# A change to a kernel

A Trainium2 kernel in Tile for eight cores. Each change is traced through the code before it is run; then its result is given, and at the end why.

## The inputs

From the reference program:

~~~python
D_MODEL = 1024
BATCH = 1
SEQ = 512
DEPTH = 1
MIX_W = D_MODEL
RET_HEADS = 4
RET_V_W = MIX_W // 2
RET_VAL_DIM = RET_V_W // RET_HEADS
RET_KEY_DIM = RET_VAL_DIM // 2
RET_QK_W = RET_HEADS * RET_KEY_DIM
RET_CHUNK = 128
DIFF_HEADS = 4
DIFF_V_W = MIX_W - RET_V_W
DIFF_HEAD_DIM = DIFF_V_W // (2 * DIFF_HEADS)
DIFF_QK_W = DIFF_HEADS * 2 * DIFF_HEAD_DIM
Q_BLOCK = 128
IN_SIZES = (RET_QK_W, RET_QK_W, RET_V_W, RET_V_W, DIFF_QK_W, DIFF_QK_W, DIFF_V_W)
IN_W = sum(IN_SIZES)
REL_BUCKETS = 32
REL_MAX_DIST = 128
N_EXPERTS = 32
TOP_K = 4
D_FF = D_MODEL
SWIGLU_ALPHA = 1.702
SWIGLU_LIMIT = 7.0
MOE_BLOCK = 128
NORM_EPS = 1e-6
kernel_name = "hymba_style_retention_diffattn_moe_adaln"
_drawn_inputs = setup_float32
def setup_float32(seed: int = 0) -> dict:
    key = jax.random.key(0)
    ks = jax.random.split(key, 22)
    D, E, F = D_MODEL, N_EXPERTS, D_FF
    nrm = lambda k, shape, s: jax.random.normal(k, shape, jnp.float32) * s
    return {
        "x": nrm(ks[0], (BATCH, SEQ, D), 1.0),
        "c": nrm(ks[1], (BATCH, D), 1.0),
        "w_ada": nrm(ks[2], (DEPTH, D, 6 * D), 0.5 * D ** -0.5),
        "b_ada": nrm(ks[3], (DEPTH, 6 * D), 0.01),
        "norm1_w": 1.0 + nrm(ks[4], (DEPTH, D), 0.02),
        "w_in": nrm(ks[5], (DEPTH, D, IN_W), D ** -0.5),
        "lam_q1": nrm(ks[6], (DEPTH, DIFF_HEAD_DIM), 0.1),
        "lam_k1": nrm(ks[7], (DEPTH, DIFF_HEAD_DIM), 0.1),
        "lam_q2": nrm(ks[8], (DEPTH, DIFF_HEAD_DIM), 0.1),
        "lam_k2": nrm(ks[9], (DEPTH, DIFF_HEAD_DIM), 0.1),
        "subln_w": 1.0 + nrm(ks[10], (DEPTH, 2 * DIFF_HEAD_DIM), 0.02),
        "rel_bias": nrm(ks[11], (REL_BUCKETS, DIFF_HEADS), 0.5),
        "w_out": nrm(ks[12], (DEPTH, MIX_W, D), MIX_W ** -0.5),
        "norm2_w": 1.0 + nrm(ks[13], (DEPTH, D), 0.02),
        "w_router": nrm(ks[14], (DEPTH, D, E), D ** -0.5),
        "b_router": nrm(ks[15], (DEPTH, E), 0.01),
        "w1": nrm(ks[16], (DEPTH, E, D, 2 * F), D ** -0.5),
        "b1": nrm(ks[17], (DEPTH, E, 2 * F), 0.01),
        "w2": nrm(ks[18], (DEPTH, E, F, D), F ** -0.5),
        "b2": nrm(ks[19], (DEPTH, E, D), 0.01),
        "normf_w": 1.0 + nrm(ks[20], (D,), 0.02),
    }
def setup_float32(seed=0):
    import zlib
    import numpy as np
    out = dict(_drawn_inputs(seed))
    spreads = {}
    factors = {'b_ada': 3.231,
     'norm1_w': 6.033,
     'lam_q1': 200.0,
     'lam_k1': 4.813,
     'lam_q2': 3.669,
     'lam_k2': 8.0,
     'subln_w': 7.594,
     'norm2_w': 3.618,
     'b_router': 6.99,
     'b1': 8.0,
     'b2': 64.0,
     'normf_w': 24.526}
    for name, (base, spread) in spreads.items():
        noise = np.random.default_rng([zlib.crc32(name.encode()), seed]).standard_normal(out[name].shape)
        drawn = base * np.exp(spread * noise) if base else spread * noise
        out[name] = jnp.asarray(drawn.astype(out[name].dtype))
    for name, factor in factors.items():
        out[name] = (out[name] * factor).astype(out[name].dtype)
    return out
def setup_inputs():
    return {k: jnp.asarray(v).astype(jnp.bfloat16) for k, v in setup_float32(0).items()}
~~~

## The kernel

This version passes the check below.

~~~python
import math
import numpy as np
import ml_dtypes
import concourse.bass as bass
from concourse import mybir
AF = mybir.ActivationFunctionType
OP = mybir.AluOpType
AX = mybir.AxisListType
BF = mybir.dt.bfloat16
F32 = mybir.dt.float32
CORES = ("core_a", "core_b", "hbm")
GROUPS = [list(range(8))]
C = 96
EPS = 1e-6
NEG = -1.0e30
SHIFT = 1024.0
def input_shard_spec():
    return {
        "w1": (None, CORES, None, None),
        "b1": (None, CORES, None),
        "w2": (None, CORES, None, None),
        "b2": (None, CORES, None),
        "w_out": (None, None, CORES),
        "w_router": (None, None, None),
    }
def _bf(a):
    return np.ascontiguousarray(np.asarray(a, np.float32).astype(ml_dtypes.bfloat16))
def _tables():
    pos = np.arange(512, dtype=np.float64)
    inv = 1.0 / (10000.0 ** np.linspace(0.0, 1.0, 32))
    ang = pos[:, None] * np.repeat(inv, 2)[None, :]
    sin, cos = np.sin(ang).T, np.cos(ang).T
    rot = np.zeros((4, 128, 2, 512))
    for h in range(4):
        lg = math.log(1.0 - 2.0 ** (-5.0 - h))
        dq = np.exp((pos - 256.0) * lg)[None, :]
        dk = np.exp((256.0 - pos) * lg)[None, :] * 64 ** -0.5
        rot[h, :64, 0], rot[h, :64, 1] = cos * dq, sin * dq
        rot[h, 64:, 0], rot[h, 64:, 1] = cos * dk, sin * dk
    k, q = np.arange(128)[:, None], np.arange(128)[None, :]
    tri = (k <= q).astype(np.float64)
    one, zero = np.ones((128, 128)), np.zeros((128, 128))
    mask = np.stack([
        np.concatenate([tri, zero, tri, zero], 1),
        np.concatenate([one, tri, one, tri], 1),
    ])
    ident = np.eye(128)
    anti = np.eye(128)[::-1]
    R = np.zeros((64, 64))
    for i in range(32):
        R[2 * i + 1, 2 * i] = -1.0
        R[2 * i, 2 * i + 1] = 1.0
    I64, Z64 = np.eye(64), np.zeros((64, 64))
    perm = np.concatenate([
        np.concatenate([I64, Z64], 0), np.concatenate([R, Z64], 0),
        np.concatenate([Z64, I64], 0), np.concatenate([Z64, R], 0)], 1)
    ltri = (k < q).astype(np.float64)
    fold = np.zeros((128, 4, 64))
    for t in range(4):
        for r in range(8):
            for a in range(16):
                fold[r * 16 + a, t, 16 * t + a] = 1.0
    consts = np.concatenate([anti, perm, ltri, one, fold.reshape(128, 256)], 1)
    pick = np.zeros((8, 128, 4, 64))
    for p in range(8):
        for t in range(4):
            for a in range(16):
                pick[p, 16 * p + a, t, 16 * t + a] = 1.0
    n = np.arange(768)
    rel = 511 - n
    rp = np.maximum(rel, 0)
    large = 16 + (np.log(np.maximum(rp, 1).astype(np.float32) / np.float32(16)) / np.float32(math.log(8.0)) * np.float32(16)).astype(np.int32)
    bucket = np.where(rp < 16, rp, np.minimum(large, 31))
    oh = np.zeros((33, 768))
    oh[bucket[rel >= 0], np.nonzero(rel >= 0)[0]] = 1.0
    oh[32, rel < 0] = NEG
    return rot, mask, ident, consts, pick, oh
def kernel(tc, ins, outs):
    nc = tc.nc
    V, S, PE, G = nc.vector, nc.scalar, nc.tensor, nc.gpsimd
    rot_d, mask_d, ident_d, const_d, pick_d, oh_d = _tables()
    rot_d = nc.inline_tensor(_bf(rot_d), name="rot_tab")
    mask_d = nc.inline_tensor(_bf(mask_d), name="mask_tab")
    ident_d = nc.inline_tensor(_bf(ident_d), name="ident_tab")
    const_d = nc.inline_tensor(_bf(const_d), name="const_tab")
    pick_d = nc.inline_tensor(_bf(pick_d), name="pick_tab")
    oh_d = nc.inline_tensor(_bf(oh_d), name="oh_tab")
    iota_np = np.broadcast_to(np.arange(C, dtype=np.float32), (128, C))
    iota_d = nc.inline_tensor(_bf(iota_np), name="iota_tab")
    scratch = nc.dram_tensor("bias_line", [1, 768], BF)
    pid = nc.partition_id()
    half = pid % 2
    head = pid // 2
    x, w_in, w_ada = ins["x"], ins["w_in"], ins["w_ada"]
    w1, w2 = ins["w1"], ins["w2"]
    pools = []
    def open_pool(cm):
        p = cm.__enter__()
        pools.append(cm)
        return p
    def close_pool():
        pools.pop().__exit__(None, None, None)
    keep = open_pool(tc.sbuf_pool(name="keep", bufs=1))
    wp = open_pool(tc.sbuf_pool(name="wp", bufs=2))
    pp = open_pool(tc.psum_pool(name="pp", bufs=8))
    def P(shape, dt=F32):
        return pp.tile(shape, dt, tag="bank", name="bank")
    def K(shape, dt, name):
        return keep.tile(shape, dt, name=name)
    ctx_nc = nc.allow_non_contiguous_dma(reason="small column loads")
    ctx_nc.__enter__()
    ctx_lp = nc.allow_low_precision("bf16 intermediates")
    ctx_lp.__enter__()
    cst = K([128, 896], BF, "cst")
    ident = K([128, 128], BF, "ident")[:]
    pre = open_pool(tc.sbuf_pool(name="pre", bufs=1))
    def T(shape, dt, name):
        return pre.tile(shape, dt, name=name)
    def after(dma, inst):
        tc.add_manual_dep(dma.ins, inst.ins.name,
                          mybir.DependencyInfo(mybir.DependencyClass.Sync, mybir.DependencyReason.DATA),
                          reason="keep the DMA rings free for the exchange")
    SP = nc.sync
    vec = T([128, 128], BF, "vec")
    V.memset(vec[:], 0.0)
    wa1 = pre.tile([128, 8, 256], BF, tag="wlo", name="wa1")
    xt = pre.tile([128, 4, 1024], BF, tag="big8", name="xt")
    win = pre.tile([128, 8, 768], BF, tag="win", name="win")
    anti = cst[:, 0:128]
    Pq, Rq, Pk, Rk = (cst[:, 128 + 64 * i:192 + 64 * i] for i in range(4))
    ltri, ones = cst[:, 384:512], cst[:, 512:640]
    fold = cst[:, 640:896]
    rows = lambda ap, n: ap.rearrange("o (a b) -> (o a) b", b=128)
    kp = lambda ap: ap.rearrange("(k p) n -> p k n", p=128)
    cvec = T([8, 128], BF, "cvec")
    SP.dma_start(out=cvec[:], in_=rows(ins["c"][:, :], 8))
    SP.dma_start(out=ident, in_=ident_d[:, :])
    SP.dma_start(out=wa1[:], in_=kp(w_ada[0])[:, :, bass.ds(pid * 256, 256)])
    S.dma_start(out=vec[8:16, :], in_=rows(ins["norm1_w"][:, :], 8))
    S.dma_start(out=vec[16:24, :], in_=rows(ins["norm2_w"][:, :], 8))
    S.dma_start(out=vec[24:72, :], in_=rows(ins["b_ada"][:, :], 48))
    S.dma_start(out=vec[72:73, :], in_=ins["subln_w"][:, :])
    for t in range(4):
        SP.dma_start(out=xt[:, t, :], in_=x[0, t * 128:(t + 1) * 128, :])
    wv = kp(w_in[0])
    cols = [(256, head * 128 + 2048, 128), (128, head * 128 + 1536, 128),
            (0, head * 64, 64), (64, head * 64 + 256, 64), (384, head * 128 + 512, 128),
            (512, head * 128 + 2560, 128), (640, head * 128 + 1024, 128)]
    def load_win(dst, src, n):
        return SP.dma_start(out=win[:, :, dst:dst + n], in_=wv[:, :, bass.ds(src, n)])
    load_win(*cols[0])
    oh = T([33, 768], BF, "oh")
    rb = T([33, 1], BF, "rb")
    V.memset(rb[:], 1.0)
    G.dma_start(out=rb[0:32, :], in_=ins["rel_bias"][:, bass.ds(head, 1)])
    G.dma_start(out=oh[:], in_=oh_d[:, :])
    lamv = T([1, 4, 64], BF, "lamv")
    for i, n in enumerate(("lam_q1", "lam_k1", "lam_q2", "lam_k2")):
        G.dma_start(out=lamv[:, i, :], in_=ins[n][:, :])
    rot = pre.tile([128, 2, 512], BF, tag="rot", name="rot")
    msk = pre.tile([128, 512], BF, tag="msk", name="msk")
    wa2 = wp.tile([128, 8, 512], BF, tag="w1t", name="wa2")
    wo = T([128, 8, 128], BF, "wo")
    xo = T([128, 4, 128], BF, "xo")
    wr = T([128, 8, 32], BF, "wr")
    wro = T([128, 32], BF, "wro")
    br = T([1, 32], BF, "br")
    b1t = T([32, 256], BF, "b1t")
    iota = K([128, C], BF, "iota")
    pick = K([128, 256], BF, "pick")
    epsc = K([128, 1], F32, "epsc")
    V.memset(epsc[:], EPS)
    def rsqrt(dst, src):
        n = dst.shape[0]
        S.activation(dst, src, AF.Ln, bias=epsc[0:n, :])
        S.activation(dst, dst, AF.Exp, scale=-0.5)
    S.preload_act_table_set("natural_log_exp_and_others")
    ccp = P([128, 8], BF)
    PE.transpose(ccp[:], cvec[:], ident[0:8, 0:8])
    ccol = T([128, 8], F32, "ccol")
    V.tensor_copy(ccol[:], ccp[:])
    tc_ = T([128, 8], F32, "tc")
    V.tensor_scalar(tc_[:], ccol[:], -1.0, 80.0, OP.mult, OP.min)
    cond = T([128, 8], F32, "cond")
    cexp = S.activation(cond[:], tc_[:], AF.Exp)
    V.tensor_scalar(cond[:], cond[:], 1.0, None, OP.add)
    V.reciprocal(cond[:], cond[:])
    V.tensor_tensor(cond[:], cond[:], ccol[:], OP.mult)
    condb = T([128, 8, 2], BF, "condb")
    V.tensor_copy(condb[:, :, 0], cond[:])
    V.tensor_tensor(condb[:, :, 1], cond[:], condb[:, :, 0], OP.subtract)
    red = {}
    def matvec(w, nch, name):
        p = P([128, nch, 2])
        for c in range(nch):
            for k in range(8):
                PE.matmul(p[:, c, :], w[:, k, c * 128:(c + 1) * 128], condb[:, k, :], start=(k == 0), stop=(k == 7))
        o = T([128, nch], F32, name)
        red[name] = V.tensor_reduce(o[:], p[:], AX.X, OP.add)
        return o
    def gather(dst, src, stream, pattern="R p f -> S p R f", repeat=True):
        with tc.collective(replica_groups=GROUPS, shared_outs=[dst], sems=1, stream=stream) as cc:
            (recv,) = cc.sems
            kw = {"repeat": pattern} if repeat else {"rearrange": pattern}
            inc = cc.remote_dma_broadcast_einops(dst, src, remote_sem=recv, **kw)
            cc.wait_inc(recv, inc, acquire=[dst])
    m1 = matvec(wa1, 2, "m1")
    colp = P([128, 128], BF)
    PE.transpose(colp[:], vec[:], ident)
    col = K([128, 80], F32, "col")
    V.tensor_copy(col[:], colp[:, 0:80])
    n1c, n2c, bac, slc = col[:, 8:16], col[:, 16:24], col[:, 24:72], col[:, 72:73]
    M1 = T([128, 8, 2], F32, "M1")
    gather(M1[:], m1[:], "m1")
    mod1 = T([128, 16], F32, "mod1")
    V.tensor_tensor(mod1[:], M1[:].rearrange("p r c -> p (r c)"), bac[:, 0:16], OP.add)
    a1 = T([128, 8], F32, "a1")
    V.scalar_tensor_tensor(a1[:], mod1[:, 8:16], 1.0, n1c, OP.add, OP.mult)
    sh16 = T([128, 8], BF, "sh16")
    V.tensor_copy(sh16[:], mod1[:, 0:8])
    ebias = T([1, 768], BF, "ebias")
    for j in range(2):
        pe_ = P([1, 384])
        PE.matmul(pe_[:], rb[:], oh[:, j * 384:(j + 1) * 384], start=True, stop=True)
        V.tensor_copy(ebias[:, j * 384:(j + 1) * 384], pe_[:])
    SP.dma_start(out=scratch[:, :], in_=ebias[:])
    toep = T([128, 640], BF, "toep")
    sap = scratch[:, :]
    SP.dma_start(out=toep[:], in_=bass.AP(sap.tensor, 0, [[1, 128], [1, 640]]))
    dq = []
    def paced(d, gap=2, dep=None):
        if len(dq) >= gap:
            after(d, dq[-gap])
        if dep is not None:
            after(d, dep)
        dq.append(d)
    paced(load_win(*cols[1]), dep=red["m1"])
    paced(load_win(*cols[2]))
    paced(load_win(*cols[3]))
    paced(SP.dma_start(out=rot[:], in_=rot_d[bass.ds(head, 1), :, :, :].rearrange("o p a b -> (o p) a b")), 3)
    paced(SP.dma_start(out=cst[:], in_=const_d[:, :]), 3)
    for c in cols[4:]:
        paced(load_win(*c), 3)
    paced(SP.dma_start(out=msk[:], in_=mask_d[bass.ds(half, 1), :, :].rearrange("o p a -> (o p) a")), 3)
    paced(SP.dma_start(out=wa2[:], in_=kp(w_ada[0])[:, :, bass.ds(pid * 512 + 2048, 512)]))
    SP.dma_start(out=b1t[:], in_=ins["b1"][0].rearrange("e (c f) -> (e c) f", f=256))
    SP.dma_start(out=br[:], in_=ins["b_router"][:, :])
    SP.dma_start(out=wro[:], in_=ins["w_router"][0, bass.ds(pid * 128, 128), :])
    SP.dma_start(out=iota[:], in_=iota_d[:, :])
    SP.dma_start(out=pick[:], in_=pick_d[bass.ds(pid, 1), :, :, :].rearrange("o p a b -> (o p) (a b)"))
    paced(SP.dma_start(out=wo[:], in_=kp(ins["w_out"][0])))
    paced(SP.dma_start(out=xo[:], in_=x[0].rearrange("(t p) d -> p t d", p=128)[:, :, bass.ds(pid * 128, 128)]))
    paced(SP.dma_start(out=wr[:], in_=kp(ins["w_router"][0])))
    W1, W2 = [], []
    def alloc_expert(pool):
        W1.append(pool.tile([128, 8, 2048], BF, name="w1t"))
        W2.append(pool.tile([128, 8, 1024], BF, name="w2t"))
    def load_expert(e, lo=0, hi=12, dep=None, dst=None):
        for j in range(lo, hi):
            w, src = ((dst or (W1[e], W2[e]))[j // 8], (w1, w2)[j // 8])
            step = 1 if j < 8 else 2
            k0 = (j % 8) * step
            d = SP.dma_start(out=w[:, k0:k0 + step, :], in_=kp(src[0, e])[:, k0:k0 + step, :])
            paced(d, 2, dep)
    alloc_expert(wp)
    load_expert(0)
    junk = pre.tile([128, 1024], BF, tag="rotr", name="junk")
    ss1 = T([128, 4], F32, "ss1")
    rs1 = T([128, 4], F32, "rs1")
    rm1 = T([128, 4], F32, "rm1")
    for t in range(4):
        sq = S.activation(junk[:], xt[:, t, :], AF.Square, scale=1.0 / 32.0, accum_out=ss1[:, t:t + 1])
        tc.add_manual_dep(sq.ins, cexp.ins.name,
                          mybir.DependencyInfo(mybir.DependencyClass.NoSync, mybir.DependencyReason.DATA),
                          reason="conditioning first")
    xT = T([128, 8, 512], BF, "xT")
    xps = [P([128, 2, 512], BF) for _ in range(4)]
    for t in range(4):
        for k in range(8):
            PE.transpose(xps[k // 2][:, k % 2, t * 128:(t + 1) * 128], xt[:, t, k * 128:(k + 1) * 128], ident)
    for i in range(4):
        if i % 2 == 0:
            V.tensor_copy(xT[:, 2 * i:2 * i + 2, :], xps[i][:])
        else:
            S.copy(xT[:, 2 * i:2 * i + 2, :], xps[i][:])
    S.activation(rm1[:], ss1[:], AF.Ln, bias=epsc[:])
    S.activation(rs1[:], rm1[:], AF.Exp, scale=-0.5)
    S.activation(rm1[:], rm1[:], AF.Exp, scale=0.5)
    identf = T([128, 128], F32, "identf")
    V.tensor_copy(identf[:], ident)
    onesff = pre.tile([128, 128], F32, tag="of", name="onesff")
    V.memset(onesff[:], 1.0)
    dgr = pre.tile([128, 4, 128], F32, tag="dgr", name="dgr")
    dgm = T([128, 4, 128], BF, "dgm")
    onesb = T([128, 1], BF, "onesb")
    V.memset(onesb[:], 1.0)
    for t in range(4):
        V.tensor_scalar(dgr[:, t, :], identf[:], rs1[:, t:t + 1], None, OP.mult)
        V.tensor_scalar(dgm[:, t, :], ident, rm1[:, t:t + 1], None, OP.mult)
    prb = P([128, 512])
    PE.matmul(prb[:], onesff[:], dgr[:], start=True, stop=True)
    rb512 = T([128, 512], F32, "rb512")
    S.copy(rb512[:], prb[:])
    prm = P([1, 512])
    PE.matmul(prm[:], onesb[:], dgm[:], start=True, stop=True)
    rmrow = T([1, 512], BF, "rmrow")
    S.copy(rmrow[:], prm[:])
    rotr = pre.tile([128, 2, 512], F32, tag="rotr", name="rotr")
    for i in range(2):
        G.tensor_tensor(rotr[:, i, :], rot[:, i, :], rb512[:], OP.mult)
    rso = T([128, 2], F32, "rso")
    V.tensor_copy(rso[:], rs1[:].rearrange("p (s h) -> p s h", s=2)[:, :, bass.ds(half, 1)].rearrange("p s o -> p (s o)"))
    wlo = pre.tile([128, 8, 256], BF, tag="wlo", name="wlo")
    wsc = pre.tile([128, 8, 768], BF, tag="wsc", name="wsc")
    for c0 in (256, 128):
        c1 = c0 + 128
        for k in range(8):
            V.tensor_scalar(wsc[:, k, c0:c1], win[:, k, c0:c1], a1[:, k:k + 1], None, OP.mult)
            V.scalar_tensor_tensor(wlo[:, k, c0 - 128:c1 - 128], win[:, k, c0:c1], a1[:, k:k + 1], wsc[:, k, c0:c1], OP.mult, OP.subtract)
    for k in range(8):
        S.mul(wsc[:, k, 0:128], win[:, k, 0:128], a1[:, k:k + 1])
    for k in range(8):
        if k % 2:
            V.tensor_scalar(wsc[:, k, 384:768], win[:, k, 384:768], a1[:, k:k + 1], None, OP.mult)
        else:
            S.mul(wsc[:, k, 384:768], win[:, k, 384:768], a1[:, k:k + 1])
    xsv = xT[:].rearrange("p k (s h q) -> p k s h q", s=2, h=2)
    def own(ap4):
        return ap4[:, :, bass.ds(half, 1), :].rearrange("p s o q -> p s (o q)")
    def own_row(ap2):
        return own(ap2.rearrange("p (s h q) -> p s h q", s=2, h=2))
    pkd = P([128, 512])
    for k in range(8):
        PE.matmul(pkd[:], wsc[:, k, 256:384], xT[:, k, :], start=(k == 0), stop=False)
        PE.matmul(pkd[:], wlo[:, k, 128:256], xT[:, k, :], start=False, stop=(k == 7))
    kd = pre.tile([128, 512], F32, tag="kd", name="kd")
    V.scalar_tensor_tensor(kd[:], pkd[:], 0.125, rb512[:], OP.mult, OP.mult)
    pca = P([1, 256])
    for k in range(8):
        PE.matmul(pca[:], sh16[:, k:k + 1], win[:, k, 0:256], start=(k == 0), stop=(k == 7))
    crw = T([1, 256], BF, "crw")
    V.tensor_copy(crw[:], pca[:])
    pqd = P([128, 2, 128])
    for k in range(8):
        PE.matmul(pqd[:], wsc[:, k, 128:256], own(xsv[:, k]), start=(k == 0), stop=False)
        PE.matmul(pqd[:], wlo[:, k, 0:128], own(xsv[:, k]), start=False, stop=False)
    PE.matmul(pqd[:], crw[:, 128:256], own_row(rmrow[:]), start=False, stop=True)
    qd = T([128, 2, 128], F32, "qd")
    V.tensor_tensor(qd[:], pqd[:], own_row(rb512[:]), OP.mult)
    m2 = matvec(wa2, 4, "m2")
    M2 = T([128, 8, 4], F32, "M2")
    gather(M2[:], m2[:], "m2")
    mod2 = T([128, 32], F32, "mod2")
    pqk = P([128, 512])
    for k in range(8):
        PE.matmul(pqk[:], wsc[:, k, 0:128], xT[:, k, :], start=(k == 0), stop=False)
    PE.matmul(pqk[:], crw[:, 0:128], rmrow[:], start=False, stop=True)
    t12 = pre.tile([128, 2, 512], BF, tag="t12", name="t12")
    for i in range(2):
        V.tensor_tensor(t12[:, i, :], pqk[:], rotr[:, i, :], OP.mult)
    pcv = P([128, 384])
    for k in range(8):
        PE.matmul(pcv[:], sh16[:, k:k + 1].to_broadcast([128, 128]), win[:, k, 384:768], start=(k == 0), stop=(k == 7))
    cvg = T([128, 384], F32, "cvg")
    S.copy(cvg[:], pcv[:])
    tv = t12[:].rearrange("p i (s h q) -> p i s h q", s=2, h=2)
    pqr = P([64, 2, 128])
    PE.matmul(pqr[:], Pq, own(tv[:, 0]), start=True, stop=False)
    PE.matmul(pqr[:], Rq, own(tv[:, 1]), start=False, stop=True)
    pkr = P([64, 512])
    PE.matmul(pkr[:], Pk, t12[:, 0, :], start=True, stop=False)
    PE.matmul(pkr[:], Rk, t12[:, 1, :], start=False, stop=True)
    qr = T([64, 2, 128], BF, "qr")
    kr = T([64, 512], BF, "kr")
    V.tensor_copy(qr[:], pqr[:])
    S.copy(kr[:], pkr[:])
    lp = T([1, 2, 64], F32, "lp")
    ls = T([1, 2], F32, "ls")
    for i in range(2):
        V.tensor_tensor(lp[:, i, :], lamv[:, 2 * i, :], lamv[:, 2 * i + 1, :], OP.mult)
    V.tensor_reduce(ls[:], lp[:], AX.X, OP.add)
    le = T([1, 2], F32, "le")
    S.activation(le[:], ls[:], AF.Exp)
    nl = T([1, 1], F32, "nl")
    V.scalar_tensor_tensor(nl[:], le[:, 1:2], -(0.8 - 0.6), le[:, 0:1], OP.add, OP.subtract)
    onesf = T([1, 128], F32, "onesf")
    V.memset(onesf[:], 1.0)
    pl = P([128, 1])
    PE.matmul(pl[:], onesf[:], nl[:], start=True, stop=True)
    nlam = T([128, 1], F32, "nlam")
    V.tensor_copy(nlam[:], pl[:])
    mxs = T([128, 2, 2], F32, "mxs")
    sms = T([128, 2, 2], F32, "sms")
    cfs = T([128, 2, 2], F32, "cfs")
    prs = {}
    for s in (1, 0):
        nk = 256 if s == 0 else 512
        boff = (128 - half * 128) + (256 if s == 0 else 0)
        prs[s] = T([128, 2, nk], BF, f"pr{s}")
        for m in range(2):
            ps_ = P([128, nk])
            PE.matmul(ps_[:], anti, toep[:, bass.ds(boff, nk)], start=True, stop=False)
            PE.matmul(ps_[:], qd[m * 64:(m + 1) * 64, s, :], kd[m * 64:(m + 1) * 64, 0:nk], start=False, stop=True)
            V.tensor_reduce(mxs[:, s, m:m + 1], ps_[:], AX.X, OP.max, negate=True)
            S.activation(prs[s][:, m, :], ps_[:], AF.Exp, bias=mxs[:, s, m:m + 1], accum_out=sms[:, s, m:m + 1])
        V.reciprocal(cfs[:, s, :], sms[:, s, :])
        V.tensor_tensor(cfs[:, s, 1:2], cfs[:, s, 1:2], nlam[:], OP.mult)
    vn = T([128, 4, 256], BF, "vn")
    for tp in range(2):
        pv = P([128, 2, 256])
        for j in range(2):
            t = 2 * tp + j
            for k in range(8):
                PE.matmul(pv[:, j, :], xT[:, k, t * 128:(t + 1) * 128], wsc[:, k, 384:640], start=(k == 0), stop=(k == 7))
            V.scalar_tensor_tensor(vn[:, t, :], pv[:, j, :], rs1[:, t:t + 1], cvg[:, 0:256], OP.mult, OP.add)
    pg = P([128, 2, 128])
    for s in range(2):
        for k in range(8):
            PE.matmul(pg[:, s, :], xT[:, k, bass.ds(half * 128 + 256 * s, 128)], wsc[:, k, 640:768], start=(k == 0), stop=(k == 7))
    tg = T([128, 2, 128], F32, "tg")
    zg = T([128, 2, 128], F32, "zg")
    for s in range(2):
        V.scalar_tensor_tensor(zg[:, s, :], pg[:, s, :], rso[:, s:s + 1], cvg[:, 256:384], OP.mult, OP.add)
    V.tensor_scalar(zg[:], zg[:], -40.0, None, OP.max)
    S.activation(tg[:], zg[:], AF.Exp, scale=-1.0)
    S.activation(tg[:], tg[:], AF.Ln, bias=1.0)
    S.activation(tg[:], tg[:], AF.Exp, scale=-1.0)
    sg = zg
    V.tensor_tensor(sg[:], tg[:], zg[:], OP.mult)
    yT = T([128, 4, 128], BF, "yT")
    sT = pre.tile([128, 4, 256], BF, tag="dgr", name="sT")
    for jt in range(4):
        p = P([128, 256])
        n0 = 0 if jt < 2 else 1
        PE.matmul(p[:, n0 * 128:256], kr[:, jt * 128:(jt + 1) * 128], qr[:, n0:2, :], start=True, stop=True)
        mcol = jt * 128
        V.tensor_tensor(sT[:, jt, n0 * 128:n0 * 128 + 128], p[:, n0 * 128:n0 * 128 + 128], msk[:, mcol:mcol + 128], OP.mult)
        if jt < 2:
            S.copy(sT[:, jt, 128:256], p[:, 128:256])
    pyr = P([128, 2, 128])
    for s in range(2):
        nj = 2 if s == 0 else 4
        for jt in range(nj):
            PE.matmul(pyr[:, s, :], sT[:, jt, s * 128:(s + 1) * 128], vn[:, jt, 0:128], start=(jt == 0), stop=(jt == nj - 1))
    ssr = T([128, 4], F32, "ssr")
    rsr = T([128, 4], F32, "rsr")
    junk2 = pre.tile([128, 128], F32, tag="of", name="junk2")
    yn = T([128, 4, 128], BF, "yn")
    for s in range(2):
        S.activation(junk2[:], pyr[:, s, :], AF.Square, scale=128 ** -0.5, accum_out=ssr[:, s:s + 1])
    rsqrt(rsr[:, 0:2], ssr[:, 0:2])
    for s in range(2):
        V.scalar_tensor_tensor(yn[:, s, :], pyr[:, s, :], rsr[:, s:s + 1], sg[:, s, :], OP.mult, OP.mult)
    dg = T([128, 2, 2, 128], BF, "dg")
    pyd = P([128, 2, 128])
    for s in (1, 0):
        nk = 256 if s == 0 else 512
        pr = prs[s]
        for m in range(2):
            V.tensor_scalar(dg[:, s, m, :], ident, cfs[:, s, m:m + 1], None, OP.mult)
        nj = nk // 128
        pa = P([128, nj, 128])
        for jt in range(nj):
            for m in range(2):
                PE.matmul(pa[:, jt, :], pr[:, m, jt * 128:(jt + 1) * 128], dg[:, s, m, :], start=(m == 0), stop=(m == 1))
        aT = T([128, nj, 128], BF, f"aT{s}")
        if s == 1:
            V.tensor_copy(aT[:], pa[:])
        else:
            S.copy(aT[:], pa[:])
        for jt in range(nj):
            PE.matmul(pyd[:, s, :], aT[:, jt, :], vn[:, jt, 128:256], start=(jt == 0), stop=(jt == nj - 1))
        S.activation(junk2[:], pyd[:, s, :], AF.Square, scale=128 ** -0.5, accum_out=ssr[:, 2 + s:3 + s])
        rsqrt(rsr[:, 2 + s:3 + s], ssr[:, 2 + s:3 + s])
        V.tensor_scalar(yn[:, 2 + s, :], pyd[:, s, :], rsr[:, 2 + s:3 + s], None, OP.mult)
    sl2 = T([128, 1], F32, "sl2")
    V.tensor_scalar(sl2[:], slc, 1.0 - (0.8 - 0.6), None, OP.mult)
    pyt = P([128, 4, 128], BF)
    for i in range(4):
        PE.transpose(pyt[:, i, :], yn[:, i, :], ident)
    S.copy(yT[:, 0:2, :], pyt[:, 0:2, :])
    V.tensor_scalar(yT[:, 2:4, :], pyt[:, 2:4, :], sl2[:], None, OP.mult)
    Yall = pre.tile([128, 8, 512], BF, tag="big8", name="Yall")
    gather(Yall[:], yT[:].rearrange("p a b -> p (a b)"), "y")
    V.tensor_tensor(mod2[:], M2[:].rearrange("p r c -> p (r c)"), bac[:, 16:48], OP.add)
    g1c, sh2c, sc2c, g2c = mod2[:, 0:8], mod2[:, 8:16], mod2[:, 16:24], mod2[:, 24:32]
    shf = K([128, 8], F32, "shf")
    V.tensor_copy(shf[:], sh2c)
    a2 = K([128, 8], F32, "a2")
    V.scalar_tensor_tensor(a2[:], sc2c, 1.0, n2c, OP.add, OP.mult)
    dgt = T([128, 128], BF, "dgt")
    V.tensor_scalar(dgt[:], ident, mod2[:, bass.ds(pid, 1)], None, OP.mult)
    pg1 = P([128, 128])
    PE.matmul(pg1[:], ones, dgt[:], start=True, stop=True)
    g1b = T([128, 128], F32, "g1b")
    V.tensor_copy(g1b[:], pg1[:])
    wog = wo
    for k in range(8):
        G.tensor_tensor(wog[:, k, :], wo[:, k, :], g1b[:], OP.mult)
    g2b = K([128, 1024], F32, "g2b")
    dg2 = pre.tile([128, 8, 128], BF, tag="kd", name="dg2")
    for k in range(8):
        G.tensor_scalar(dg2[:, k, :], ident, g2c[:, k:k + 1], None, OP.mult)
    for j in range(2):
        pg2 = P([128, 512])
        PE.matmul(pg2[:], ones, dg2[:, 4 * j:4 * j + 4, :], start=True, stop=True)
        S.copy(g2b[:, j * 512:(j + 1) * 512], pg2[:])
    a2o = T([128, 1], F32, "a2o")
    V.tensor_copy(a2o[:], a2[:, bass.ds(pid, 1)])
    ar = T([128, 32], F32, "ar")
    V.tensor_scalar(ar[:], wro[:], a2o[:], None, OP.mult)
    sh2b = T([128, 8], BF, "sh2b")
    V.tensor_copy(sh2b[:], sh2c)
    pc = P([1, 32])
    for k in range(8):
        PE.matmul(pc[:], sh2b[:, k:k + 1], wr[:, k, :], start=(k == 0), stop=(k == 7))
    crow = T([1, 32], F32, "crow")
    V.tensor_tensor(crow[:], pc[:], br[:], OP.add)
    pcb = P([128, 32])
    PE.matmul(pcb[:], onesf[:], crow[:], start=True, stop=True)
    cb = T([128, 32], F32, "cb")
    V.tensor_copy(cb[:], pcb[:])
    b1g = K([128, 32], F32, "b1g")
    b1l = K([128, 32], F32, "b1l")
    for i, dst in enumerate((b1g, b1l)):
        pb = P([128, 32], BF)
        PE.transpose(pb[:], b1t[:, i:256:2], ident[0:32, 0:32])
        if i == 0:
            V.tensor_copy(dst[:], pb[:])
        else:
            V.tensor_scalar(dst[:], pb[:], 0.5, 0.5, OP.mult, OP.add)
    alloc_expert(wp)
    px1T = P([128, 2, 2, 128])
    for hf in range(2):
        first = True
        for ty in range(2):
            for hd in range(4):
                PE.matmul(px1T[:, :, hf, :], wog[:, ty * 4 + hd, :],
                          Yall[:, hd * 2 + hf, ty * 256:(ty + 1) * 256].rearrange("p (s q) -> p s q", s=2),
                          start=first, stop=False)
                first = False
        for s in range(2):
            PE.matmul(px1T[:, s, hf, :], xo[:, 2 * s + hf, :], ident, start=False, stop=(s == 1))
    load_expert(1)
    x1T = pre.tile([128, 512], F32, tag="t12", name="x1T")
    V.tensor_copy(x1T[:], px1T[:].rearrange("p s h q -> p (s h q)"))
    px1 = P([128, 4, 128])
    for t in range(4):
        s, hf = t // 2, t % 2
        for ty in range(2):
            for hd in range(4):
                PE.matmul(px1[:, t, :], Yall[:, hd * 2 + hf, ty * 256 + s * 128:ty * 256 + s * 128 + 128],
                          wog[:, ty * 4 + hd, :], start=(ty == 0 and hd == 0), stop=False)
        PE.matmul(px1[:, t, :], ident, xo[:, t, :], start=False, stop=True)
    pay1 = T([128, 4, 33], F32, "pay1")
    for t in range(4):
        S.activation(junk2[:], px1[:, t, :], AF.Square, scale=1.0 / 32.0, accum_out=pay1[:, t, 32:33])
    pay2 = pre.tile([128, 512], BF, tag="msk", name="pay2")
    S.copy(pay2[:], px1[:].rearrange("p t q -> p (t q)"))
    plg = P([128, 4, 32])
    for t in range(4):
        PE.matmul(plg[:, t, :], x1T[:, t * 128:(t + 1) * 128], ar[:], start=True, stop=True)
    V.tensor_copy(pay1[:, :, 0:32], plg[:])
    St = pre.tile([128, 8, 132], F32, tag="win", name="St")
    Xall = K([128, 8, 4, 128], BF, "Xall")
    gather(St[:], pay1[:].rearrange("p a b -> p (a b)"), "st")
    gather(Xall[:].rearrange("p r t q -> p r (t q)"), pay2[:], "x1")
    minus = T([128, 16], BF, "minus")
    V.memset(minus[:], -SHIFT / 128.0)
    lg = T([128, 4, 33], F32, "lg")
    V.tensor_reduce(lg[:].rearrange("p a b -> p (a b)"), St[:].rearrange("p r f -> p f r"), AX.X, OP.add)
    rs2 = K([128, 4], F32, "rs2")
    rsqrt(rs2[:], lg[:, :, 32])
    l = T([128, 4, 32], F32, "l")
    V.tensor_tensor(l[:], lg[:, :, 0:32], rs2[:].unsqueeze(2).to_broadcast([128, 4, 32]), OP.mult)
    V.tensor_tensor(l[:], l[:], cb[:].unsqueeze(1).to_broadcast([128, 4, 32]), OP.add)
    mx = T([128, 4, 8], F32, "mx")
    for t in range(4):
        V.max(mx[:, t, :], l[:, t, :])
    lo = T([128, 4, 8], F32, "lo")
    V.tensor_copy(lo[:, :, 0:4], mx[:, :, 0:4])
    V.tensor_copy(lo[:, :, 4:8], l[:, :, bass.ds(pid * 4, 4)])
    maskf = K([128, 4, 4], F32, "maskf")
    V.tensor_tensor(maskf[:], lo[:, :, 4:8], mx[:, :, 3:4].to_broadcast([128, 4, 4]), OP.is_ge)
    maskb = K([128, 4, 4], BF, "maskb")
    V.tensor_copy(maskb[:], maskf[:])
    ppos = P([128, 4, 4])
    PE.matmul(ppos[:].rearrange("p a b -> p (a b)"), ones, minus[:], start=True, stop=False)
    PE.matmul(ppos[:], ltri, maskb[:], start=False, stop=False)
    for d in range(1, 4):
        PE.matmul(ppos[:, d:4, :], ones, maskb[:, 0:4 - d, :], start=False, stop=(d == 3))
    val = K([128, 4, 4], F32, "val")
    V.scalar_tensor_tensor(val[:], maskf[:], SHIFT, ppos[:], OP.mult, OP.add)
    sel = K([128, 4, 4, C], BF, "sel")
    for e in range(4):
        for t in range(4):
            V.tensor_scalar(sel[:, t, e, :], iota[:], val[:, t, e:e + 1], rs2[:, t:t + 1], OP.is_equal, OP.mult)
    ld = T([128, 4, 8], F32, "ld")
    V.tensor_tensor(ld[:], lo[:], mx[:, :, 0:1].to_broadcast([128, 4, 8]), OP.subtract)
    ex = T([128, 4, 8], F32, "ex")
    S.activation(ex[:], ld[:], AF.Exp)
    se = T([128, 4], F32, "se")
    V.tensor_reduce(se[:], ex[:, :, 0:4], AX.X, OP.add)
    V.reciprocal(se[:], se[:])
    gt = K([128, 4, 4], F32, "gt")
    V.tensor_tensor(gt[:], ex[:, :, 4:8], maskf[:], OP.mult)
    V.tensor_tensor(gt[:], gt[:], se[:].unsqueeze(2).to_broadcast([128, 4, 4]), OP.mult)
    tc.keep_in_program_order(S.preload_act_table_set("exp_and_others"))
    close_pool()
    mo = open_pool(tc.sbuf_pool(name="mo", bufs=1))
    def M(shape, dt, name):
        return mo.tile(shape, dt, name=name)
    alloc_expert(mo)
    load_expert(2)
    alloc_expert(wp)
    load_expert(3)
    Xg = M([128, 8, 4, C], BF, "Xg")
    def dispatch(ep):
        es = slice(2 * ep, 2 * ep + 2)
        for kk in range(4):
            pgx = P([128, 2, 2, C])
            for i in range(2):
                for t in range(4):
                    PE.matmul(pgx[:, i], Xall[:, 2 * kk + i, t, :], sel[:, t, es, :], start=(t == 0), stop=(t == 3))
            for i in range(2):
                k = 2 * kk + i
                if i == 0:
                    V.tensor_scalar(Xg[:, k, es], pgx[:, i], a2[:, k:k + 1], shf[:, k:k + 1], OP.mult, OP.add)
                else:
                    S.activation(Xg[:, k, es], pgx[:, i], AF.Identity, scale=a2[:, k:k + 1], bias=shf[:, k:k + 1])
    dispatch(0)
    selg = M([128, 4, 4, C + 1], BF, "selg")
    GT = M([C + 1, 4, 512], BF, "GT")
    Y = M([C + 1, 4, 1024], BF, "Y")
    V.tensor_copy(selg[:, :, :, C:C + 1], gt[:].unsqueeze(3))
    for e in range(4):
        for t in range(4):
            G.tensor_scalar(selg[:, t, e, 0:C], iota[:], val[:, t, e:e + 1], gt[:, t, e:e + 1], OP.is_equal, OP.mult)
    nfb = M([32, 1024], BF, "nfb")
    SP.dma_start(out=nfb[:], in_=ins["normf_w"][:].unsqueeze(0).to_broadcast([32, 1024]))
    SP.dma_start(out=Y[C:C + 1, :, :], in_=ins["b2"][:, :, :])
    for e in range(4):
        G.tensor_tensor(Y[C:C + 1, e, :], Y[C:C + 1, e, :], g2b[C:C + 1, :], OP.mult)
    work = open_pool(tc.sbuf_pool(name="work", bufs=2))
    for e in range(4):
        hg = work.tile([128, 8, C], BF, name="hg")
        hl = work.tile([128, 8, C], BF, name="hl")
        th = work.tile([128, 8, C], BF, name="th")
        act = work.tile([128, 8, C], BF, name="act")
        for cb4 in range(2):
            if e == 0 and cb4 == 1:
                dispatch(1)
            pgl, pln = P([128, 4, C]), P([128, 4, C])
            for c4 in range(4):
                c = cb4 * 4 + c4
                for i, pt in enumerate((pgl, pln)):
                    for k in range(8):
                        PE.matmul(pt[:, c4, :], W1[e][:, k, c * 256 + i:c * 256 + 256:2], Xg[:, k, e, :], start=(k == 0), stop=(k == 7))
            sl = slice(cb4 * 4, cb4 * 4 + 4)
            V.tensor_tensor(hg[:, sl, :], pgl[:], b1g[:, e * 8 + cb4 * 4:e * 8 + cb4 * 4 + 4].unsqueeze(2).to_broadcast([128, 4, C]), OP.add)
            for c4 in range(4):
                c = cb4 * 4 + c4
                S.activation(hl[:, c, :], pln[:, c4, :], AF.Identity, scale=0.5, bias=b1l[:, e * 8 + c:e * 8 + c + 1])
            V.tensor_scalar(hg[:, sl, :], hg[:, sl, :], 7.0, None, OP.min)
            S.activation(th[:, sl, :], hg[:, sl, :], AF.Tanh, scale=0.851)
            V.tensor_scalar(hl[:, sl, :], hl[:, sl, :], -3.0, 4.0, OP.max, OP.min)
            V.scalar_tensor_tensor(th[:, sl, :], th[:, sl, :], 1.0, hg[:, sl, :], OP.add, OP.mult)
            V.tensor_tensor(act[:, sl, :], th[:, sl, :], hl[:, sl, :], OP.mult)
        for dh in range(2):
            py = P([C, 512])
            for c in range(8):
                PE.matmul(py[:], act[:, c, :], W2[e][:, c, dh * 512:(dh + 1) * 512], start=(c == 0), stop=(c == 7))
            V.tensor_tensor(Y[0:C, e, dh * 512:(dh + 1) * 512], py[:], g2b[0:C, dh * 512:(dh + 1) * 512], OP.mult)
        pgt = P([C + 1, 512], BF)
        for t in range(4):
            PE.transpose(pgt[:, t * 128:(t + 1) * 128], selg[:, t, e, :], ident)
        S.copy(GT[:, e, :], pgt[:])
    tc.keep_in_program_order(S.preload_act_table_set("natural_log_exp_and_others"))
    ex2 = wp.tile([128, 2, 4, 1024], BF, tag="w2t", name="ex2")
    pay3, rec = ex2[:, 0], ex2[:, 1]
    allf = wp.tile([32, 2, 8, 1024], BF, tag="w1t", name="allf")
    ov = outs[0][0].rearrange("(t r a) d -> t a r d", t=4, r=8)
    flat = lambda ap: ap.rearrange("p t d -> p (t d)")
    fcol = lambda tab, t, pc: tab[:, t * 64 + 32 * pc:t * 64 + 32 * pc + 32]
    pzs = {}
    for pc in range(2):
        ts = (2 * pc, 2 * pc + 1)
        pzs[pc] = [P([32, 512]) for _ in range(2)]
        for dh in range(2):
            for t in ts:
                PE.matmul(pzs[pc][dh][:], fcol(pick, t, pc), Xall[:, dh * 4:dh * 4 + 4, t, :], start=(t == ts[0]), stop=False)
    for pc in range(2):
        for t in (2 * pc, 2 * pc + 1):
            for dh in range(2):
                po = P([128, 512])
                for e in range(4):
                    PE.matmul(po[:], GT[:, e, t * 128:(t + 1) * 128], Y[:, e, dh * 512:(dh + 1) * 512], start=(e == 0), stop=(e == 3))
                if dh == 0:
                    V.tensor_copy(pay3[:, t, 0:512], po[:])
                else:
                    S.copy(pay3[:, t, 512:1024], po[:])
        gather(flat(rec[:, 2 * pc:2 * pc + 2, :]), flat(pay3[:, 2 * pc:2 * pc + 2, :]), f"rs{pc}", "R (S a) f -> S (R a) f", repeat=False)
    junk3 = M([32, 512], F32, "junk3")
    for pc in range(2):
        ts = (2 * pc, 2 * pc + 1)
        fss = M([32, 2], F32, f"fss{pc}")
        fs = M([32, 1], F32, f"fs{pc}")
        fin = M([32, 1024], BF, f"fin{pc}")
        pz = pzs[pc]
        for dh in range(2):
            for t in ts:
                PE.matmul(pz[dh][:], fcol(fold, t, pc), rec[:, t, dh * 512:(dh + 1) * 512], start=False, stop=(t == ts[1]))
        for dh in range(2):
            S.activation(junk3[:], pz[dh][:], AF.Square, scale=1.0 / 32.0, accum_out=fss[:, dh:dh + 1])
        V.tensor_tensor(fs[:], fss[:, 0:1], fss[:, 1:2], OP.add)
        rsqrt(fs[:], fs[:])
        for dh in range(2):
            V.scalar_tensor_tensor(fin[:, dh * 512:(dh + 1) * 512], pz[dh][:], fs[:], nfb[:, dh * 512:(dh + 1) * 512], OP.mult, OP.mult)
        gather(allf[:, pc], fin[:], f"fin{pc}")
        for t in ts:
            SP.dma_start(out=ov[t], in_=allf[16 * (t % 2):16 * (t % 2) + 16, pc, :, :])
    while pools:
        close_pool()
    ctx_lp.__exit__(None, None, None)
    ctx_nc.__exit__(None, None, None)
~~~

## The check

Each version is built for the chip and then run in the instruction-level simulator with its race detector on. The run must end, and the outputs must be finite and agree with the reference within bounds. A version can fail by a data race, a semaphore race, a deadlock, NaN or inf, wrong values, a read of memory that it has not written, or a refusal by the build. The simulator fills memory that was never written with NaN and refuses most reads of bytes that still belong to an earlier tile. Tile gives a tile its slot at its first write; tiles of one tag take their slots in the order in which the code first writes them, while other ready work may be reordered; a deadlock over slots is found when the kernel is built. The race detector takes semaphore waits and drains, with what follows from them, as order. Queue order serves between TensorE's matmuls and transposes, except in the row-tile case below; on another engine it does not order a compute instruction's write after an earlier compute instruction's read, whatever the distance. It also counts as data races, when nothing orders them, two engines on one PSUM bank and 32-partition quadrant, reads included; two matmuls from different row tiles of one tiling mode into one bank and quadrant; and two Pool instructions in which different Q7 cores both read or both write the same 16 partitions, the cores being counted from each operand's start partition. A wait on an engine's compute instruction covers its earlier compute instructions. Most reads of SBUF or PSUM bytes last written under another tensor's name are refused, padding included.

## Change 1, to the kernel above

~~~diff
--- before.py
+++ after.py
@@ -120,6 +120,10 @@
         tc.add_manual_dep(dma.ins, inst.ins.name,
                           mybir.DependencyInfo(mybir.DependencyClass.Sync, mybir.DependencyReason.DATA),
                           reason="keep the DMA rings free for the exchange")
+    def behind(op, inst):
+        tc.add_manual_dep(op.ins, inst.ins.name,
+                          mybir.DependencyInfo(mybir.DependencyClass.NoSync, mybir.DependencyReason.DATA),
+                          reason="queue order")
     SP = nc.sync
     vec = T([128, 128], BF, "vec")
     V.memset(vec[:], 0.0)
@@ -135,12 +139,13 @@
     cvec = T([8, 128], BF, "cvec")
     SP.dma_start(out=cvec[:], in_=rows(ins["c"][:, :], 8))
     SP.dma_start(out=ident, in_=ident_d[:, :])
-    SP.dma_start(out=wa1[:], in_=kp(w_ada[0])[:, :, bass.ds(pid * 256, 256)])
     S.dma_start(out=vec[8:16, :], in_=rows(ins["norm1_w"][:, :], 8))
     S.dma_start(out=vec[16:24, :], in_=rows(ins["norm2_w"][:, :], 8))
     S.dma_start(out=vec[24:72, :], in_=rows(ins["b_ada"][:, :], 48))
     S.dma_start(out=vec[72:73, :], in_=ins["subln_w"][:, :])
     for t in range(4):
+        if t == 2:
+            SP.dma_start(out=wa1[:], in_=kp(w_ada[0])[:, :, bass.ds(pid * 256, 256)])
         SP.dma_start(out=xt[:, t, :], in_=x[0, t * 128:(t + 1) * 128, :])
     wv = kp(w_in[0])
     cols = [(256, head * 128 + 2048, 128), (128, head * 128 + 1536, 128),
@@ -188,14 +193,15 @@
     V.tensor_tensor(cond[:], cond[:], ccol[:], OP.mult)
     condb = T([128, 8, 2], BF, "condb")
     V.tensor_copy(condb[:, :, 0], cond[:])
-    V.tensor_tensor(condb[:, :, 1], cond[:], condb[:, :, 0], OP.subtract)
-    red = {}
+    last_cond = V.tensor_tensor(condb[:, :, 1], cond[:], condb[:, :, 0], OP.subtract)
+    red = {"cond": last_cond}
     def matvec(w, nch, name):
         p = P([128, nch, 2])
         for c in range(nch):
             for k in range(8):
                 PE.matmul(p[:, c, :], w[:, k, c * 128:(c + 1) * 128], condb[:, k, :], start=(k == 0), stop=(k == 7))
         o = T([128, nch], F32, name)
+        red[name + "c"] = red.get("cond")
         red[name] = V.tensor_reduce(o[:], p[:], AX.X, OP.add)
         return o
     def gather(dst, src, stream, pattern="R p f -> S p R f", repeat=True):
@@ -215,7 +221,7 @@
     mod1 = T([128, 16], F32, "mod1")
     V.tensor_tensor(mod1[:], M1[:].rearrange("p r c -> p (r c)"), bac[:, 0:16], OP.add)
     a1 = T([128, 8], F32, "a1")
-    V.scalar_tensor_tensor(a1[:], mod1[:, 8:16], 1.0, n1c, OP.add, OP.mult)
+    got_a1 = V.scalar_tensor_tensor(a1[:], mod1[:, 8:16], 1.0, n1c, OP.add, OP.mult)
     sh16 = T([128, 8], BF, "sh16")
     V.tensor_copy(sh16[:], mod1[:, 0:8])
     ebias = T([1, 768], BF, "ebias")
@@ -234,7 +240,7 @@
         if dep is not None:
             after(d, dep)
         dq.append(d)
-    paced(load_win(*cols[1]), dep=red["m1"])
+    paced(load_win(*cols[1]), dep=red["m1c"])
     paced(load_win(*cols[2]))
     paced(load_win(*cols[3]))
     paced(SP.dma_start(out=rot[:], in_=rot_d[bass.ds(head, 1), :, :, :].rearrange("o p a b -> (o p) a b")), 3)
@@ -255,24 +261,22 @@
     def alloc_expert(pool):
         W1.append(pool.tile([128, 8, 2048], BF, name="w1t"))
         W2.append(pool.tile([128, 8, 1024], BF, name="w2t"))
-    def load_expert(e, lo=0, hi=12, dep=None, dst=None):
+    def load_expert(e, gap, lo=0, hi=12, dep=None, dst=None):
         for j in range(lo, hi):
             w, src = ((dst or (W1[e], W2[e]))[j // 8], (w1, w2)[j // 8])
             step = 1 if j < 8 else 2
             k0 = (j % 8) * step
             d = SP.dma_start(out=w[:, k0:k0 + step, :], in_=kp(src[0, e])[:, k0:k0 + step, :])
-            paced(d, 2, dep)
+            paced(d, gap, dep)
     alloc_expert(wp)
-    load_expert(0)
+    load_expert(0, 3)
     junk = pre.tile([128, 1024], BF, tag="rotr", name="junk")
     ss1 = T([128, 4], F32, "ss1")
     rs1 = T([128, 4], F32, "rs1")
     rm1 = T([128, 4], F32, "rm1")
     for t in range(4):
         sq = S.activation(junk[:], xt[:, t, :], AF.Square, scale=1.0 / 32.0, accum_out=ss1[:, t:t + 1])
-        tc.add_manual_dep(sq.ins, cexp.ins.name,
-                          mybir.DependencyInfo(mybir.DependencyClass.NoSync, mybir.DependencyReason.DATA),
-                          reason="conditioning first")
+        behind(sq, cexp)
     xT = T([128, 8, 512], BF, "xT")
     xps = [P([128, 2, 512], BF) for _ in range(4)]
     for t in range(4):
@@ -310,6 +314,11 @@
         G.tensor_tensor(rotr[:, i, :], rot[:, i, :], rb512[:], OP.mult)
     rso = T([128, 2], F32, "rso")
     V.tensor_copy(rso[:], rs1[:].rearrange("p (s h) -> p s h", s=2)[:, :, bass.ds(half, 1)].rearrange("p s o -> p (s o)"))
+    pca = P([1, 256])
+    for k in range(8):
+        PE.matmul(pca[:], sh16[:, k:k + 1], win[:, k, 0:256], start=(k == 0), stop=(k == 7))
+    crw = T([1, 256], BF, "crw")
+    V.tensor_copy(crw[:], pca[:])
     wlo = pre.tile([128, 8, 256], BF, tag="wlo", name="wlo")
     wsc = pre.tile([128, 8, 768], BF, tag="wsc", name="wsc")
     for c0 in (256, 128):
@@ -334,12 +343,7 @@
         PE.matmul(pkd[:], wsc[:, k, 256:384], xT[:, k, :], start=(k == 0), stop=False)
         PE.matmul(pkd[:], wlo[:, k, 128:256], xT[:, k, :], start=False, stop=(k == 7))
     kd = pre.tile([128, 512], F32, tag="kd", name="kd")
-    V.scalar_tensor_tensor(kd[:], pkd[:], 0.125, rb512[:], OP.mult, OP.mult)
-    pca = P([1, 256])
-    for k in range(8):
-        PE.matmul(pca[:], sh16[:, k:k + 1], win[:, k, 0:256], start=(k == 0), stop=(k == 7))
-    crw = T([1, 256], BF, "crw")
-    V.tensor_copy(crw[:], pca[:])
+    last_kd = V.scalar_tensor_tensor(kd[:], pkd[:], 0.125, rb512[:], OP.mult, OP.mult)
     pqd = P([128, 2, 128])
     for k in range(8):
         PE.matmul(pqd[:], wsc[:, k, 128:256], own(xsv[:, k]), start=(k == 0), stop=False)
@@ -377,7 +381,8 @@
     lp = T([1, 2, 64], F32, "lp")
     ls = T([1, 2], F32, "ls")
     for i in range(2):
-        V.tensor_tensor(lp[:, i, :], lamv[:, 2 * i, :], lamv[:, 2 * i + 1, :], OP.mult)
+        lpi = V.tensor_tensor(lp[:, i, :], lamv[:, 2 * i, :], lamv[:, 2 * i + 1, :], OP.mult)
+        behind(lpi, last_kd)
     V.tensor_reduce(ls[:], lp[:], AX.X, OP.add)
     le = T([1, 2], F32, "le")
     S.activation(le[:], ls[:], AF.Exp)
@@ -497,14 +502,6 @@
     wog = wo
     for k in range(8):
         G.tensor_tensor(wog[:, k, :], wo[:, k, :], g1b[:], OP.mult)
-    g2b = K([128, 1024], F32, "g2b")
-    dg2 = pre.tile([128, 8, 128], BF, tag="kd", name="dg2")
-    for k in range(8):
-        G.tensor_scalar(dg2[:, k, :], ident, g2c[:, k:k + 1], None, OP.mult)
-    for j in range(2):
-        pg2 = P([128, 512])
-        PE.matmul(pg2[:], ones, dg2[:, 4 * j:4 * j + 4, :], start=True, stop=True)
-        S.copy(g2b[:, j * 512:(j + 1) * 512], pg2[:])
     a2o = T([128, 1], F32, "a2o")
     V.tensor_copy(a2o[:], a2[:, bass.ds(pid, 1)])
     ar = T([128, 32], F32, "ar")
@@ -541,7 +538,8 @@
                 first = False
         for s in range(2):
             PE.matmul(px1T[:, s, hf, :], xo[:, 2 * s + hf, :], ident, start=False, stop=(s == 1))
-    load_expert(1)
+    load_expert(1, 2, 0, 7)
+    load_expert(1, 3, 7, 12)
     x1T = pre.tile([128, 512], F32, tag="t12", name="x1T")
     V.tensor_copy(x1T[:], px1T[:].rearrange("p s h q -> p (s h q)"))
     px1 = P([128, 4, 128])
@@ -565,6 +563,14 @@
     Xall = K([128, 8, 4, 128], BF, "Xall")
     gather(St[:], pay1[:].rearrange("p a b -> p (a b)"), "st")
     gather(Xall[:].rearrange("p r t q -> p r (t q)"), pay2[:], "x1")
+    g2b = K([128, 1024], F32, "g2b")
+    dg2 = pre.tile([128, 8, 128], BF, tag="kd", name="dg2")
+    for k in range(8):
+        G.tensor_scalar(dg2[:, k, :], ident, g2c[:, k:k + 1], None, OP.mult)
+    for j in range(2):
+        pg2 = P([128, 512])
+        PE.matmul(pg2[:], ones, dg2[:, 4 * j:4 * j + 4, :], start=True, stop=True)
+        S.copy(g2b[:, j * 512:(j + 1) * 512], pg2[:])
     minus = T([128, 16], BF, "minus")
     V.memset(minus[:], -SHIFT / 128.0)
     lg = T([128, 4, 33], F32, "lg")
@@ -611,9 +617,9 @@
     def M(shape, dt, name):
         return mo.tile(shape, dt, name=name)
     alloc_expert(mo)
-    load_expert(2)
+    load_expert(2, 4)
     alloc_expert(wp)
-    load_expert(3)
+    load_expert(3, 4)
     Xg = M([128, 8, 4, C], BF, "Xg")
     def dispatch(ep):
         es = slice(2 * ep, 2 * ep + 2)
@@ -706,16 +712,22 @@
         fss = M([32, 2], F32, f"fss{pc}")
         fs = M([32, 1], F32, f"fs{pc}")
         fin = M([32, 1024], BF, f"fin{pc}")
+        zn = M([32, 1024], F32, f"zn{pc}")
         pz = pzs[pc]
         for dh in range(2):
             for t in ts:
                 PE.matmul(pz[dh][:], fcol(fold, t, pc), rec[:, t, dh * 512:(dh + 1) * 512], start=False, stop=(t == ts[1]))
         for dh in range(2):
             S.activation(junk3[:], pz[dh][:], AF.Square, scale=1.0 / 32.0, accum_out=fss[:, dh:dh + 1])
+            V.tensor_tensor(zn[:, dh * 512:dh * 512 + 512], pz[dh][:], nfb[:, dh * 512:dh * 512 + 512], OP.mult)
         V.tensor_tensor(fs[:], fss[:, 0:1], fss[:, 1:2], OP.add)
         rsqrt(fs[:], fs[:])
         for dh in range(2):
-            V.scalar_tensor_tensor(fin[:, dh * 512:(dh + 1) * 512], pz[dh][:], fs[:], nfb[:, dh * 512:(dh + 1) * 512], OP.mult, OP.mult)
+            d = slice(dh * 512, dh * 512 + 512)
+            if dh == 0:
+                V.tensor_scalar(fin[:, d], zn[:, d], fs[:], None, OP.mult)
+            else:
+                S.mul(fin[:, d], zn[:, d], fs[:])
         gather(allf[:, pc], fin[:], f"fin{pc}")
         for t in ts:
             SP.dma_start(out=ov[t], in_=allf[16 * (t % 2):16 * (t % 2) + 16, pc, :, :])
~~~

### Trace

**Step 1. The hunks in order.**
1. New helper `behind`: a NoSync edge between two instructions.
2. The `wa1` load moves between `xt[:, 1]` and `xt[:, 2]` on SP.
3. `last_cond` is named, and `red["m1c"]` holds it.
4. `got_a1` is named and never used.
5. The `cols[1]` load depends on `red["m1c"]` instead of `red["m1"]`.
6. `load_expert` takes `gap`; expert 0 uses 3. The Square edge goes through `behind`.
7. `pca` and `crw` move ahead of `wlo`/`wsc`. This changes the order in tag "bank".
8. `lpi` goes behind `last_kd`.
9. `g2b`, `dg2` and `pg2` move after the "x1" gather. Tags are "kd" and "bank".
10. Expert 1 is split into 0–6 at gap 2 and 7–11 at gap 3. Experts 2 and 3 use gap 4.
11. New `zn` [32, 1024] F32 in pool `mo`, one per `pc`. The final scaling is split between V and S.

**Step 2. Early loads and edges.** Could the move of `wa1` let a reader see an unwritten tile? `matvec(wa1, 2, "m1")` still follows the load in the code, and Tile's RAW tracking covers it. `wlo` shares tag "wlo" and is written much later, after those matmuls. Nothing breaks.

`red = {"cond": last_cond}` exists before `matvec` runs `red[name + "c"] = red.get("cond")`, so `red["m1c"]` is an instruction, not None. `paced(..., dep=red["m1c"])` then makes a Sync edge from a VectorE write to a DMA. `last_cond` depends only on `cvec` and `ident`, both loaded earlier on SP. There is no cycle.

**Step 3. The pacing counts.** With gap 3, `after(d, dq[-gap])` names the third-last DMA. Before expert 0 the list holds: `cols[1..3]` (3), `rot`, `cst`, `cols[4..6]` (3), `msk`, `wa2`, `wo`, `xo`, `wr`, which is 13 entries. So j=0 waits on `wo`, j=1 on `xo`, j=5 on expert 0's j=2, and j=11 on its j=8.

For expert 1, j=7 at gap 3 waits on j=4. For expert 2, j=0 at gap 4 waits on expert 1's j=8. Every edge points to an earlier DMA on SP.

Each DMA writes its own slice: `k0` runs 0..7 for W1 and 0, 2, 4, 6 for W2. Two in flight share no bytes. Tag "w1t" of `wp` is first written as `wa2`, W1[0], W1[1], W1[3], `allf`, the same order as before. More in flight changes pace, not order.

**Step 4. `pca` earlier.** Is `win[:, :, 0:256]` complete there? Columns 128–255 come from `cols[1]`, 0–63 from `cols[2]` and 64–127 from `cols[3]`, all issued earlier. `sh16` is written by V from `mod1`, after the M1 gather. Bank order becomes `prb`, `prm`, `pca`, `pkd`, `pqd`.

`pca` needs nothing from `pkd`, and `crw` is its only reader, so its bank comes free. `crw[:, 128:256]` is read later by the `pqd` matmul. Closed.

**Step 5. `behind(lpi, last_kd)`.** Both are VectorE instructions. `last_kd` reads `pkd` and `rb512`; neither depends on `lp`, `nl` or `nlam`. The `lp` chain reaches only `cfs`. No loop forms.

**Step 6. `g2b` later.** Does anything read `g2b` before its new place? Its readers are the Pool multiply on `Y[C:C+1]` and the V writes of `Y[0:C]`, both in the expert phase. `dg2` takes the "kd" slot from `kd`: 512·4 = 2048 bytes against 8·128·2 = 2048. The last reads of `kd` are the score matmuls, long before.

The Pool operands `dg2`, `ident` and `g2c` are all in SBUF and start at partition 0, so each Q7 core keeps its own 16 partitions. `pg2` takes banks after `plg` and before `ppos`; `S.copy` frees them. `pre` closes later, after the matmuls that read `dg2`. This move is safe.

**Step 7. Operands of the final scaling.** `zn` is V, one PSUM input `pz` and one SBUF input `nfb`, both from partition 0. A VectorE instruction may take at most one PSUM tensor, and this takes one. The S Square and the V multiply both read `pz[dh]`. The two reads share a bank, and Tile orders two engines on one bank within a tensor. `S.mul(fin, zn, fs[:])` has a per-partition scale, the form of the earlier `S.mul(wsc, win, a1)`. The product (pz·nfb)·fs equals the earlier one up to rounding. `zn[:, d]` is written for both halves before each read. The values hold.

**Step 8. Space for `zn`.** Each `zn` costs 1024·4 = 4096 bytes per partition, under two names `zn0` and `zn1`: 8192 in `mo` with `bufs=1`. Is there room? At the end `keep`, `wp`, `mo` and `work` are all open; `pre` is closed. In bytes per partition, rounded up to 32:

- `keep`: cst 1792, ident 256, iota 192, pick 512, epsc 32, col 320, shf and a2 64, b1g and b1l 256, Xall 8192, rs2 32, maskf 64, maskb 32, val 64, sel 3072, gt 64, g2b 4096. Sum 19040.
- `wp`: 2·32768 + 2·16384 = 98304. `ex2` (16384) and `allf` (32768) fit those slots.
- `mo` without `zn`: w1t 32768, w2t 16384, Xg 6144, selg 3104, GT 4096, Y 8192, nfb 2048, junk3 2048, fss and fs 128, fin 4096. Sum 79008.
- `work`: four names, two slots each, 8·96·2 = 1536: 12288.

Before the change: 19040 + 98304 + 79008 + 12288 = 208640. After: 216832.

The Trainium skill's SBUF page gives 224 KiB active less 16 KiB of DMA descriptor scratch, about 208 KiB, or 212992 bytes. The old sum leaves 4352 bytes; 8192 more overruns by 3840.

**Step 9. Testing the overrun.** Could padding be to blame? Rounding adds only some tens of bytes here, far under 3840.

Could the `zn` tiles share a slot? Their names are `f"zn{pc}"`, so they are separate, and both lie in `mo`. Could `work` be gone by then? It is opened after `Y` and closed only by the final `while pools`. Could W1[2] in `mo` give up its bytes? Its tag keeps its slot while the pool is open.

Does the other phase contradict the limit? `keep` + `wp` + `pre` has `pre` at about 95040 bytes, which gives about 212384, just under 212992. The passing code fits the same limit.

**Step 10. Weighing.** The moved loads, edges, `pca` and `g2b` all close. The one fault is the 8192 bytes of `zn0` and `zn1`, which should take the last phase to 216832 bytes against 212992. That is met at allocation, before any instruction runs. The remaining doubt is whether the builder's exact limit is the 208 KiB figure, or whether it reuses a dead tag's space. The forecast is a refusal by the build for lack of SBUF.

Verdict before the run: the build refuses it (chance of passing: 9 in 100).

### Result

The version was refused by the build.

~~~text
ValueError: Not enough space for pool "work" with 12 kb per partition, max_allocated=0 in MemoryType.SB. There was 8.09375 kb per partition left
Pool allocated at kernel.py:114
~~~

## Trying a fix

Step 8 found this fault. Pool "work" needs its 12 kb, 12288 bytes, and 8.09375 kb is 8288, so 4000 are missing against the trace's 3840. `zn0` and `zn1` hold 8192 in `mo`; they need slots already there, such as those of W1[2] and W2[2].

~~~diff
--- before.py
+++ after.py
@@ -713,5 +713,5 @@
         fs = M([32, 1], F32, f"fs{pc}")
         fin = M([32, 1024], BF, f"fin{pc}")
-        zn = M([32, 1024], F32, f"zn{pc}")
+        zn = mo.tile([32, 1024], F32, tag=("w1t", "w2t")[pc], name=f"zn{pc}")
         pz = pzs[pc]
         for dh in range(2):
~~~

Each `zn` takes 4096 bytes inside a slot of `mo` that holds 32768 or 16384, so 8192 bytes return and "work" finds 16480 for its 12288. The new order is that a `zn` write waits for expert 2's matmuls, which come earlier in the code and need nothing from `zn`, so no slot cycle forms. Every byte read is first written as `zn`. The remaining risk is a race or deadlock that the refusal hid. Chance of passing: 89 in 100.

The patched version passed the check.

The run confirms that sharing the slots of W1[2] and W2[2] cures the fault for the check, and that no race or deadlock stood behind the refusal; the patched version was not run on a chip. It keeps the whole change. The wait on expert 2's matmuls adds no new order, since `zn` needs `rec`, which comes from all four experts. No other place has to be mended, and no run tested a hunk alone.

## Why change 1 failed

The rule, from the message, is that a pool's bytes must fit beside every pool still open. `mo` pays for its tail tiles although the code requests them only after `work` is opened. Before the change the last phase had room to spare, since the final scaling read `pz` and wrote `fin` with no tile between them.

On a chip. The build refuses this version, so no program exists and nothing reaches a chip.

The trace in hindsight. The forecast was right, for the right cause. Step 8 decided it, by adding up the pools that are open together. Its shape sums recount correctly (19040, 98304, 79008, 12288).

Two margins in step 8 are false against the message: "leaves 4352 bytes" should be 4192, and "overruns by 3840", which step 9 repeats, should be 4000. The 160 bytes between come from the 212992 taken from the skill page; the message implies 212832 if the tile sums are complete. What takes them is not printed. Step 9's "some tens of bytes" of rounding is also too low: by the printed shapes it is 148 bytes in this phase (44 in `keep`, 104 in `mo`), which is still far under the shortage.

The result settles step 10's doubts: the limit lies close to that figure, and the builder did not reuse a dead tag's space by itself. The space is shared once the code names the tag, as the patched version does. The other steps were not run in the failing version, but the patched version keeps their lines, apart from the slots of `zn`, and it passed.

To carry over. When a change adds tiles to a pool that stays open beside others, add up the bytes per partition of all pools open together, counting tiles that the code requests only later and each tag's slots at its largest tile, and compare the sum with the space. A sum that comes within a few hundred bytes of an approximate limit leaves the answer open; it does not show that the pools do not fit.
